# A change to a kernel

A Trainium2 kernel in Tile. Each change is traced through the code before it is run; then its result is given, and at the end why.

## The inputs

From the reference program:

~~~python
D_MODEL = 1024
BATCH = 1
SEQ = 256
DEPTH = 2
HEAD_DIM = 64
ROT_DIM = HEAD_DIM // 4
ROPE_THETA = 500000.0
DIFF_HEADS = 4
DIFF_VDIM = 2 * HEAD_DIM
SB_HEADS = 8
MOBA_HEADS = 8
MOBA_BLOCK = 256
MOBA_TOPK = 3
MOBA_Q_CHUNK = 64
Q_BLOCK = 128
FFN_DIM = 2816
NORM_EPS = 1e-6
DIFF_QK_W = DIFF_HEADS * 2 * HEAD_DIM
DIFF_W = DIFF_HEADS * DIFF_VDIM
SB_W = SB_HEADS * HEAD_DIM
MOBA_W = MOBA_HEADS * HEAD_DIM
IN_SIZES = (DIFF_QK_W, DIFF_QK_W, DIFF_W, SB_W, SB_W, SB_W, MOBA_W, MOBA_W, MOBA_W, D_MODEL, D_MODEL, D_MODEL)
IN_W = 3 * (DIFF_QK_W + DIFF_QK_W // 2) + 3 * SB_W + 3 * MOBA_W - 3 * (DIFF_QK_W // 2) + 3 * D_MODEL - 3 * DIFF_QK_W + DIFF_QK_W * 2 + DIFF_W
kernel_name = "hybrid_diff_stickbreak_moba_macaron"
_drawn_inputs = setup_inputs
def setup_inputs(seed: int = 0) -> dict:
    key = jax.random.key(seed)
    ks = jax.random.split(key, 24)
    f32 = jnp.float32
    def nrm(k, shape, fan_in):
        return jax.random.normal(k, shape, f32) * (fan_in ** -0.5)
    def gain(k, shape):
        return 1.0 + 0.02 * jax.random.normal(k, shape, f32)
    L, D = DEPTH, D_MODEL
    return {
        "x": jax.random.normal(ks[0], (BATCH, SEQ, D), f32),
        "w_in": nrm(ks[1], (L, D, IN_W), D),
        "w_diff_o": nrm(ks[2], (L, DIFF_W, D), DIFF_W),
        "w_sb_o": nrm(ks[3], (L, SB_W, D), SB_W),
        "w_moba_o": nrm(ks[4], (L, MOBA_W, D), MOBA_W),
        "w_out": nrm(ks[5], (L, D, D), D),
        "lam_q1": 0.1 * jax.random.normal(ks[6], (L, HEAD_DIM), f32),
        "lam_k1": 0.1 * jax.random.normal(ks[7], (L, HEAD_DIM), f32),
        "lam_q2": 0.1 * jax.random.normal(ks[8], (L, HEAD_DIM), f32),
        "lam_k2": 0.1 * jax.random.normal(ks[9], (L, HEAD_DIM), f32),
        "diff_norm_g": gain(ks[10], (L, DIFF_VDIM)),
        "ffn1_wg": nrm(ks[11], (L, D, FFN_DIM), D),
        "ffn1_wu": nrm(ks[12], (L, D, FFN_DIM), D),
        "ffn1_wd": nrm(ks[13], (L, FFN_DIM, D), FFN_DIM),
        "ffn2_wg": nrm(ks[14], (L, D, FFN_DIM), D),
        "ffn2_wu": nrm(ks[15], (L, D, FFN_DIM), D),
        "ffn2_wd": nrm(ks[16], (L, FFN_DIM, D), FFN_DIM),
        "g_ffn1_pre": gain(ks[17], (L, D)),
        "g_ffn1_post": gain(ks[18], (L, D)),
        "g_mix_pre": gain(ks[19], (L, D)),
        "g_mix_post": gain(ks[20], (L, D)),
        "g_ffn2_pre": gain(ks[21], (L, D)),
        "g_ffn2_post": gain(ks[22], (L, D)),
    }
def setup_inputs(seed=0):
    import zlib
    import numpy as np
    out = dict(_drawn_inputs(seed))
    spreads = {}
    factors = {'lam_q2': 3.227,
     'diff_norm_g': 3.524,
     'g_ffn1_post': 3.798,
     'g_mix_post': 2.82,
     'g_ffn2_pre': 4.358,
     'g_ffn2_post': 18.982}
    for name, (base, spread) in spreads.items():
        noise = np.random.default_rng([zlib.crc32(name.encode()), seed]).standard_normal(out[name].shape)
        drawn = base * np.exp(spread * noise) if base else spread * noise
        out[name] = __import__('jax').numpy.asarray(drawn.astype(out[name].dtype))
    for name, factor in factors.items():
        out[name] = (out[name] * factor).astype(out[name].dtype)
    return out
~~~

## The kernel

This version passes the check below.

~~~python
import math
from contextlib import ExitStack
import concourse.bass as bass
import concourse.tile as tile
from concourse import mybir
from concourse._compat import with_exitstack
F32 = mybir.dt.float32
F32R = mybir.dt.float32r
BF16 = mybir.dt.bfloat16
AF = mybir.ActivationFunctionType
ALU = mybir.AluOpType
AX = mybir.AxisListType
PSUM = bass.MemoryType.PSUM
P = 128
D = 1024
KD = D // P
SEQ = 256
NT = SEQ // P
L = 2
FF = 2816
FC = 256
NFC = FF // FC
HEADS = 8
HD = 64
ROT = 16
EPS = 1e-6
BIG = 1.0e30
BLK = 2048
FFN_BLKS = 3 * NFC
IN_CHUNKS = 15
MIX_BLKS = 2 * IN_CHUNKS + 6 + 4
LAYER_BLKS = 2 * FFN_BLKS + MIX_BLKS
LAG = 4
AHEAD = 2
W_BUFS = 6
RAW_BUFS = 2
C_ID, C_MS, C_MZ, C_TRI, C_ONE, C_ROPE = 0, 128, 256, 384, 512, 640
C_W = C_ROPE + NT * 2 * ROT
class Stream:
    def __init__(self, nc, wall, raw, wp):
        self.nc, self.wall, self.raw, self.wp = nc, wall, raw, wp
        self.ready = {}
        self.n = 0
    def upto(self, j):
        nc = self.nc
        while self.n < min(j, L * LAYER_BLKS):
            i = self.n
            w = self.raw.tile([P, BLK], F32, tag="raw", name=f"raw{i}")
            nc.sync.dma_start(w, self.wall[i])
            hi = self.wp.tile([P, BLK], F32R, tag="whi", name=f"whi{i}")
            lo = self.wp.tile([P, BLK], F32R, tag="wlo", name=f"wlo{i}")
            nc.scalar.activation(hi, w, AF.Copy)
            nc.vector.tensor_sub(lo, w, hi.bitcast(F32))
            self.ready[i] = (hi, lo)
            self.n += 1
    def get(self, j):
        self.upto(j + 1)
        return self.ready[j]
@with_exitstack
def trunk(ctx: ExitStack, tc, x, wall, gpre, gpost, lamv, dgain, cst, out):
    nc = tc.nc
    cp = ctx.enter_context(tc.tile_pool(name="const", bufs=1))
    raw = ctx.enter_context(tc.tile_pool(name="raw", bufs=RAW_BUFS))
    wp = ctx.enter_context(tc.tile_pool(name="w", bufs=W_BUFS))
    sp = ctx.enter_context(tc.tile_pool(name="act", bufs=2))
    ps = ctx.enter_context(tc.tile_pool(name="ps", bufs=2, space=PSUM))
    xs = []
    for t in range(NT):
        xt = cp.tile([P, D], F32, tag=f"x{t}", name=f"x{t}")
        nc.scalar.dma_start(xt, x[t * P:(t + 1) * P, :])
        xs.append(xt)
    cs = sp.tile([P, C_W], F32, tag="t4", name="cs", bufs=4)
    nc.scalar.dma_start(cs, cst)
    lv = sp.tile([P, L, 4, HD], F32, tag="t4", name="lv", bufs=4)
    nc.scalar.dma_start(lv, bass.AP(tensor=lamv.tensor, offset=lamv.offset,
                                    ap=[[0, P], [1, L * 4 * HD]]))
    dg = cp.tile([P, L], F32, tag="dg", name="dg")
    nc.scalar.dma_start(dg, dgain)
    w = Stream(nc, wall, raw, wp)
    w.upto(AHEAD)
    ident = cp.tile([P, P], F32, tag="ident", name="ident")
    nc.vector.tensor_copy(ident, cs[:, C_ID:C_ID + P])
    rope_t = cp.tile([P, NT * 2 * ROT], F32, tag="rope", name="rope_t")
    nc.vector.tensor_copy(rope_t, cs[:, C_ROPE:C_W])
    rope = rope_t.rearrange("p (t k r) -> p t k r", t=NT, k=2)
    ident_b = cp.tile([P, P], BF16, tag="identb", name="ident_b")
    nc.vector.tensor_copy(ident_b, ident)
    mask_s = cp.tile([P, 4, P], BF16, tag="masks", name="mask_s")
    mask_z = cp.tile([P, 4, P], BF16, tag="maskz", name="mask_z")
    for m, c in ((mask_s, C_MS), (mask_z, C_MZ)):
        nc.vector.tensor_copy(m, cs[:, None, c:c + P].to_broadcast([P, 4, P]))
    tri = cp.tile([P, 2, P], F32R, tag="tri", name="tri")
    nc.vector.tensor_copy(tri, cs[:, C_TRI:C_TRI + 2 * P].rearrange("p (a b) -> p a b", a=2))
    lam = cp.tile([P, L], F32, tag="lam", name="lam")
    lprod = sp.tile([P, L, 2, HD], F32, tag="t4", name="lprod", bufs=4)
    lsum = cp.tile([P, L, 2], F32, tag="lsum", name="lsum")
    nc.vector.tensor_mul(lprod, lv[:, :, 0:4:2, :], lv[:, :, 1:4:2, :])
    nc.vector.tensor_reduce(lsum, lprod, axis=AX.X, op=ALU.add)
    nc.scalar.activation(lsum, lsum, AF.Exp)
    linit = [0.8 - 0.6 * math.exp(-0.3 * l) for l in range(L)]
    for l in range(L):
        nc.vector.scalar_tensor_tensor(lam[:, l:l + 1], lsum[:, l, 0:1], linit[l], lsum[:, l, 1:2],
                                       op0=ALU.add, op1=ALU.subtract)
        nc.vector.tensor_scalar(dg[:, l:l + 1], dg[:, l:l + 1], 1.0 - linit[l], None, op0=ALU.mult)
    nhalf = cp.tile([P, 4], F32, tag="nhalf", name="nhalf")
    nc.gpsimd.memset(nhalf, -0.5)
    gains = {}
    def gain(kind, i):
        if (kind, i) not in gains:
            src = gpre if kind == "pre" else gpost
            g = sp.tile([P, D], F32, tag="gain", name=f"g{kind}{i}", bufs=2)
            nc.sync.dma_start(g, bass.AP(tensor=src.tensor, offset=src.offset + i * D,
                                         ap=[[0, P], [1, D]]))
            gains[kind, i] = g
        return gains[kind, i]
    def rstd_of(ssq, n, k, scale, name):
        r = sp.tile([P, k], F32, tag="rstd", name=name, bufs=4)
        nc.gpsimd.tensor_scalar(r, ssq, scale ** -2 / n, EPS * scale ** -2, op0=ALU.mult, op1=ALU.add)
        nc.gpsimd.tensor_tensor(r, r, nhalf[:, :k], op=ALU.pow)
        return r
    def sumsq(src, n, name):
        junk = sp.tile([P, n], F32, tag="t4", name=name + "j", bufs=4)
        s = sp.tile([P, 1], F32, tag="ssq", name=name + "s", bufs=4)
        nc.scalar.activation(junk, src, AF.Square, accum_out=s)
        return s
    def split_T(src, nk, name, tag, bufs):
        hi = sp.tile([P, nk, P], F32R, tag=tag + "h", name=name + "h", bufs=bufs)
        lo = sp.tile([P, nk, P], F32R, tag=tag + "l", name=name + "l", bufs=bufs)
        for a in range(0, nk, 4):
            n = min(4, nk - a)
            pt = ps.tile([P, 4, P], F32, tag="tr", name=f"{name}p{a}")
            for k in range(n):
                nc.tensor.transpose(pt[:, k, :], src[:, (a + k) * P:(a + k + 1) * P], ident)
            nc.scalar.activation(hi[:, a:a + n], pt[:, :n], AF.Copy)
            nc.vector.tensor_sub(lo[:, a:a + n], pt[:, :n], hi[:, a:a + n].bitcast(F32))
        return hi, lo
    def prenorm(t, i, name):
        ssq = sumsq(xs[t], D, name)
        r = rstd_of(ssq, D, 1, 1.0, name + "r")
        xn = sp.tile([P, D], F32, tag="t4", name=name + "n", bufs=4)
        nc.vector.scalar_tensor_tensor(xn, xs[t], r, gain("pre", i), op0=ALU.mult, op1=ALU.mult)
        return split_T(xn, KD, name + "T", "xT", NT)
    def postnorm(t, acc, i, scale, name):
        ssq = sumsq(acc, D, name)
        r = rstd_of(ssq, D, 1, scale, name + "r")
        y = sp.tile([P, D], F32, tag="t4", name=name + "y", bufs=4)
        nc.vector.scalar_tensor_tensor(y, acc, r, gain("post", i), op0=ALU.mult, op1=ALU.mult)
        nc.vector.tensor_add(xs[t], xs[t], y)
    def mm3(o, xT, k, wblk, kk, width, first, last):
        xh, xl = xT
        wh, wl = (b.rearrange("p (k n) -> p k n", n=width) for b in wblk)
        banks = range(0, width, 512)
        for n in banks:
            nc.tensor.matmul(o[:, n:n + 512], xh[:, k, :], wh[:, kk, n:n + 512],
                             start=first, stop=False)
            nc.tensor.matmul(o[:, n:n + 512], xh[:, k, :], wl[:, kk, n:n + 512],
                             start=False, stop=False)
        for n in banks:
            nc.tensor.matmul(o[:, n:n + 512], xl[:, k, :], wh[:, kk, n:n + 512],
                             start=False, stop=last)
    def proj(o, xT, j, nhb):
        for hb in range(nhb):
            wb = w.get(j + hb)
            for kk in range(4):
                mm3(o, xT, 4 * hb + kk, wb, kk, 512, hb == 0 and kk == 0,
                    hb == nhb - 1 and kk == 3)
            yield
    def wide(acc, xT, k0, j, first, last):
        wb = w.get(j)
        for kk in range(2):
            mm3(acc, xT, k0 + kk, wb, kk, D, first and kk == 0, last and kk == 1)
    def ffn(t, l, which, j):
        nm = f"f{l}{which}{t}"
        xT = prenorm(t, 3 * l + (0 if which == 0 else 2), nm)
        acc = ps.tile([P, D], F32, tag="acc", name=nm + "acc")
        hs = {}
        def down(c):
            wide(acc, hs.pop(c), 0, jd[c], c == 0, c == NFC - 1)
        ju, jd, n = {}, {}, j
        for c in range(NFC):
            ju[c] = n
            n += 2
            if c:
                jd[c - 1] = n
                n += 1
        jd[NFC - 1] = n
        for c in range(NFC):
            gu = ps.tile([P, 512], F32, tag="gu", name=f"{nm}gu{c}")
            yield from proj(gu, xT, ju[c], 2)
            s = sp.tile([P, FC], F32, tag="tok", name=f"{nm}s{c}", bufs=4)
            nc.scalar.activation(s, gu[:, :FC], AF.Silu)
            h = sp.tile([P, FC], F32, tag="tok", name=f"{nm}h{c}", bufs=4)
            nc.vector.tensor_mul(h, s, gu[:, FC:])
            hs[c] = split_T(h, FC // P, f"{nm}hT{c}", "mT", 4)
            if c:
                down(c - 1)
                yield
        down(NFC - 1)
        yield
        postnorm(t, acc, 3 * l + (0 if which == 0 else 2), 0.5, nm + "o")
    kT, vS = {}, {}
    def rotate(src, t, name):
        s = src.rearrange("p (h d) -> p h d", d=HD)
        cc = rope[:, t, 0, None, :].to_broadcast([P, HEADS, ROT])
        sn = rope[:, t, 1, :]
        h = ROT // 2
        a = sp.tile([P, HEADS, ROT], F32, tag="rot", name=name + "ra", bufs=4)
        b = sp.tile([P, HEADS, ROT], F32, tag="rot", name=name + "rb", bufs=4)
        nc.vector.tensor_mul(a, s[:, :, :ROT], cc)
        nc.vector.tensor_mul(b[:, :, :h], s[:, :, h:ROT], sn[:, None, :h].to_broadcast([P, HEADS, h]))
        nc.vector.tensor_mul(b[:, :, h:], s[:, :, :h], sn[:, None, h:].to_broadcast([P, HEADS, h]))
        nc.vector.tensor_add(s[:, :, :ROT], a, b)
    def heads_T(o, t, scale, rot, name, tag, bufs):
        tok = sp.tile([P, 512], F32, tag="tok", name=name + "tok", bufs=4)
        nc.scalar.activation(tok, o, AF.Copy, scale=scale)
        if rot:
            rotate(tok, t, name)
        pt = ps.tile([P, 4, P], F32, tag="tr", name=name + "p")
        for k in range(4):
            nc.tensor.transpose(pt[:, k, :], tok[:, k * P:(k + 1) * P], ident)
        r = sp.tile([P, 4, P], F32, tag=tag, name=name, bufs=bufs)
        nc.scalar.activation(r, pt, AF.Copy)
        return r
    def head(a, h):
        return a[(h % 2) * HD:(h % 2 + 1) * HD, h // 2, :]
    def split(src, name, tag, bufs, scale=1.0):
        hi = sp.tile([P, 4, P], F32R, tag=tag + "h", name=name + "h", bufs=bufs)
        lo = sp.tile([P, 4, P], F32R, tag=tag + "l", name=name + "l", bufs=bufs)
        nc.scalar.activation(hi, src, AF.Copy, scale=scale)
        if isinstance(scale, float):
            nc.vector.tensor_sub(lo, src, hi.bitcast(F32))
        else:
            nc.vector.scalar_tensor_tensor(lo, src, scale, hi.bitcast(F32), op0=ALU.mult,
                                           op1=ALU.subtract)
        return hi, lo
    def groups(t):
        per = 8 // (t + 1)
        return [range(g * per, (g + 1) * per) for g in range(t + 1)]
    def softmax(t, mixer, qT, ms, name):
        nk, n = (t + 1) * P, len(ms) // 2
        s = ps.tile([P, 2, n, nk], F32, tag="acc", name=name + "S")
        for b in range(2):
            nc.tensor.matmul(s[:, b, :, t * P:], ident_b, mask_s[:, :n, :],
                             start=True, stop=False, skip_group_check=True)
        for i, m in enumerate(ms):
            for kb in range(t + 1):
                nc.tensor.matmul(s[:, i % 2, i // 2, kb * P:(kb + 1) * P], head(qT, m),
                                 head(kT[mixer, kb], m),
                                 start=False, stop=True, skip_group_check=True)
        mn = sp.tile([P, 2, n], F32, tag="mn", name=name + "m")
        nc.vector.tensor_reduce(mn, s, axis=AX.X, op=ALU.min)
        e = sp.tile([P, 2, n, nk], F32, tag="t4", name=name + "e", bufs=4)
        sm = sp.tile([P, 2, n], F32, tag="sm", name=name + "s")
        for i in range(2 * n):
            b, i = i % 2, i // 2
            nc.scalar.activation(e[:, b, i, :], s[:, b, i, :], AF.Exp, bias=mn[:, b, i:i + 1],
                                 scale=-1.0, accum_out=sm[:, b, i:i + 1])
        r = sp.tile([P, 2, n], F32, tag="rs", name=name + "r")
        nc.vector.reciprocal(r, sm)
        return e, r
    def maps_T(e, cols, t, name):
        pt = ps.tile([P, 4, P], F32, tag="tr", name=name + "p")
        blocks = [(a, kb) for a in cols for kb in range(t + 1)]
        for n, (a, kb) in enumerate(blocks):
            nc.tensor.transpose(pt[:, n, :], e[:, a % 2, a // 2, kb * P:(kb + 1) * P], ident)
        r = sp.tile([P, 4, P], F32, tag="tok", name=name, bufs=4)
        nc.scalar.activation(r[:, :len(blocks)], pt[:, :len(blocks)], AF.Copy)
        return {b: r[:, n, :] for n, b in enumerate(blocks)}
    def diff_attention(t, l, qT, name):
        po = sp.tile([P, 4, P], F32, tag="tok", name=name + "o", bufs=4)
        for g, ms in enumerate(groups(t)):
            e, r = softmax(t, "a", qT, ms, f"{name}g{g}")
            n = len(ms) // 2
            lr = sp.tile([P, n], F32, tag="lr", name=f"{name}lr{g}")
            nc.vector.tensor_scalar(lr, r[:, 1, :], lam[:, l:l + 1], None, op0=ALU.mult)
            for i in range(n):
                nc.vector.tensor_scalar(e[:, 1, i, :], e[:, 1, i, :], lr[:, i:i + 1], None,
                                        op0=ALU.mult)
                nc.vector.scalar_tensor_tensor(e[:, 0, i, :], e[:, 0, i, :], r[:, 0, i:i + 1],
                                               e[:, 1, i, :], op0=ALU.mult, op1=ALU.subtract)
            wT = maps_T(e, range(0, 2 * n, 2), t, f"{name}T{g}")
            pa = ps.tile([P, n, P], F32, tag="tr", name=f"{name}a{g}")
            for i in range(n):
                h = ms[0] // 2 + i
                for kb in range(t + 1):
                    nc.tensor.matmul(pa[:, i, :], wT[2 * i, kb], vS["a", kb][:, h * P:(h + 1) * P],
                                     start=kb == 0, stop=kb == t, skip_group_check=True)
            nc.scalar.activation(po[:, ms[0] // 2:ms[0] // 2 + n, :], pa, AF.Copy)
        sq = sp.tile([P, 4, P], F32, tag="tok", name=name + "sq", bufs=4)
        nc.scalar.activation(sq, po, AF.Square)
        ssq = sp.tile([P, 4], F32, tag="ssq4", name=name + "ssq")
        nc.vector.tensor_reduce(ssq, sq, axis=AX.X, op=ALU.add)
        rs = rstd_of(ssq, P, 4, 1.0, name + "rs")
        nc.vector.tensor_mul(po, po, rs[:, :, None].to_broadcast([P, 4, P]))
        pt = ps.tile([P, 4, P], F32, tag="tr", name=name + "at")
        for h in range(4):
            nc.tensor.transpose(pt[:, h, :], po[:, h, :], ident)
        return split(pt, name + "y", "mT", 4, dg[:, l:l + 1])
    def moba_attention(t, qT, name):
        y = [sp.tile([P, 4, P], F32R, tag="mT" + x, name=f"{name}y{x}", bufs=4) for x in "hl"]
        for g, ms in enumerate(groups(t)):
            e, r = softmax(t, "c", qT, ms, f"{name}g{g}")
            n = len(ms)
            for i in range(n):
                eh = e[:, i % 2, i // 2, :]
                nc.vector.tensor_scalar(eh, eh, r[:, i % 2, i // 2:i // 2 + 1], None, op0=ALU.mult)
            pa = ps.tile([P, n // 2, P], F32, tag="gu", name=f"{name}a{g}")
            per = 4 // (t + 1)
            for c in range(n // per):
                cols = range(c * per, (c + 1) * per)
                pT = maps_T(e, cols, t, f"{name}T{g}{c}")
                for i in cols:
                    for kb in range(t + 1):
                        nc.tensor.matmul(head(pa, i), vS["c", kb][:, ms[i] * HD:(ms[i] + 1) * HD],
                                         pT[i, kb], start=kb == 0, stop=kb == t, skip_group_check=True)
            put(pa, y, ms)
        return y
    def put(pa, y, ms):
        c = slice(ms[0] // 2, ms[0] // 2 + len(ms) // 2)
        nc.scalar.activation(y[0][:, c, :], pa, AF.Copy)
        nc.vector.tensor_sub(y[1][:, c, :], pa, y[0][:, c, :].bitcast(F32))
    def stick_attention(t, qT, name):
        y = [sp.tile([P, 4, P], F32R, tag="mT" + x, name=f"{name}y{x}", bufs=4) for x in "hl"]
        for g, ms in enumerate(groups(t)):
            nm = f"{name}g{g}"
            n = len(ms) // 2
            blocks = range(t + 1)
            z = ps.tile([P, 2, t + 1, n, P], F32, tag="acc", name=nm + "z")
            for b in range(2):
                nc.tensor.matmul(z[:, b, t], ident_b, mask_z[:, :n, :], start=True, stop=False,
                                 skip_group_check=True)
            for kb in blocks:
                for i, h in enumerate(ms):
                    nc.tensor.matmul(z[:, i % 2, kb, i // 2, :], head(kT["b", kb], h), head(qT, h),
                                     start=False, stop=True, skip_group_check=True)
            a = sp.tile([P, 2, t + 1, n, P], F32, tag="t4", name=nm + "a", bufs=4)
            nc.scalar.activation(a, z, AF.Abs)
            nc.scalar.activation(a, a, AF.Exp, scale=-1.0)
            nc.scalar.activation(a, a, AF.Ln, bias=1.0)
            nc.vector.scalar_tensor_tensor(a, z, 0.0, a, op0=ALU.max, op1=ALU.add)
            sh = sp.tile([P, 2, t + 1, n, P], F32R, tag="t4", name=nm + "sh", bufs=4)
            sl = sp.tile([P, 2, t + 1, n, P], F32R, tag="t4", name=nm + "sl", bufs=4)
            nc.scalar.activation(sh, a, AF.Copy)
            nc.vector.tensor_sub(sl, a, sh.bitcast(F32))
            for b in range(2):
                for kb in blocks:
                    for k2 in range(kb, t + 1):
                        for s in (sh, sl):
                            nc.tensor.matmul(z[:, b, kb], tri[:, 0 if k2 == kb else 1, :],
                                             s[:, b, k2], start=False, stop=True,
                                             skip_group_check=True)
            wt = sp.tile([P, 2, t + 1, n, P], F32, tag="t4", name=nm + "w", bufs=4)
            nc.scalar.activation(wt, z, AF.Exp)
            pa = ps.tile([P, n, P], F32, tag="tr", name=nm + "o")
            for i, h in enumerate(ms):
                for kb in blocks:
                    nc.tensor.matmul(head(pa, i), vS["b", kb][:, h * HD:(h + 1) * HD],
                                     wt[:, i % 2, kb, i // 2, :],
                                     start=kb == 0, stop=kb == t, skip_group_check=True)
            put(pa, y, ms)
        return y
    def mixer(t, l, j):
        nm = f"m{l}{t}"
        xT = prenorm(t, 3 * l + 1, nm)
        ys = {}
        mg = sp.tile([P, D], F32, tag="mg", name=nm + "mg", bufs=2)
        def gated(mx, j):
            for n in range(2):
                o = ps.tile([P, 512], F32, tag="gu", name=f"{nm}{mx}g{n}")
                yield from proj(o, xT, j, 2)
                s = sp.tile([P, 512], F32, tag="tok", name=f"{nm}{mx}s{n}", bufs=4)
                nc.scalar.activation(s, o, AF.Sigmoid)
                o = ps.tile([P, 512], F32, tag="gu", name=f"{nm}{mx}y{n}")
                yield from proj(o, ys[mx], j + 2, 1)
                j += 3
                m = mg[:, n * 512:(n + 1) * 512]
                if mx == "a":
                    nc.vector.tensor_mul(m, s, o)
                else:
                    nc.vector.tensor_mul(s, s, o)
                    nc.vector.tensor_add(m, m, s)
        for mx in "abc":
            qT = None
            for part in range(3):
                o = ps.tile([P, 512], F32, tag="gu", name=f"{nm}{mx}{part}")
                yield from proj(o, xT, j, 2)
                j += 2
                n = f"{nm}{mx}{'qkv'[part]}"
                if part == 0:
                    qT = heads_T(o, t, 0.125 if mx == "b" else -0.125, mx != "b", n, "qT", 5)
                elif part == 1:
                    kT[mx, t] = heads_T(o, t, 1.0, mx != "b", n, "qT", 5)
                else:
                    v = sp.tile([P, 512], F32, tag="v", name=n, bufs=3)
                    nc.scalar.activation(v, o, AF.Copy)
                    vS[mx, t] = v
            n = f"{nm}{mx}"
            if mx == "a":
                ys[mx] = diff_attention(t, l, qT, n)
            elif mx == "b":
                ys[mx] = stick_attention(t, qT, n)
                yield from gated("a", j)
                j += 6
            else:
                ys[mx] = moba_attention(t, qT, n)
                yield from gated("b", j)
                yield from gated("c", j + 6)
                j += 12
        mT = split_T(mg, KD, nm + "gT", "xT", NT)
        acc = ps.tile([P, D], F32, tag="acc", name=nm + "acc")
        for q in range(4):
            wide(acc, mT, 2 * q, j + q, q == 0, q == 3)
            yield
        postnorm(t, acc, 3 * l + 1, 1.0, nm + "o")
    def tokens(t):
        for l in range(L):
            j = l * LAYER_BLKS
            yield from ffn(t, l, 0, j)
            yield from mixer(t, l, j + FFN_BLKS)
            yield from ffn(t, l, 1, j + FFN_BLKS + MIX_BLKS)
        nc.scalar.dma_start(out[t * P:(t + 1) * P, :], xs[t])
    lanes = [tokens(t) for t in range(NT)]
    for step in range(L * LAYER_BLKS + LAG + 1):
        w.upto(step + 1 + AHEAD)
        next(lanes[0], None)
        if step >= LAG:
            next(lanes[1], None)
    for lane in lanes:
        for _ in lane:
            pass
def _blocks(a):
    import numpy as np
    def f(n):
        return np.asarray(a[n])
    layers = []
    for l in range(L):
        def ffn(n):
            wg = f(n + "_wg")[l].reshape(KD, P, NFC, FC)
            wu = f(n + "_wu")[l].reshape(KD, P, NFC, FC)
            gu = np.stack([wg, wu], axis=3)
            gu = gu.transpose(2, 0, 1, 3, 4).reshape(NFC, 2, 4, P, 512)
            gu = gu.transpose(0, 1, 3, 2, 4).reshape(NFC, 2, P, BLK)
            wd = f(n + "_wd")[l].reshape(NFC, 2, P, D).transpose(0, 2, 1, 3).reshape(NFC, P, BLK)
            order = []
            for c in range(NFC):
                order += [gu[c, 0], gu[c, 1]]
                if c:
                    order.append(wd[c - 1])
            return order + [wd[NFC - 1]]
        win = f("w_in")[l].reshape(2, 4, P, IN_CHUNKS, 512).transpose(3, 0, 2, 1, 4)
        win = win.reshape(IN_CHUNKS, 2, P, BLK)
        def chunks(c):
            return [win[c + i, h] for i in range(3) for h in range(2)]
        def gated(i, n):
            wo = f(n)[l].reshape(4, P, 2, 512).transpose(2, 1, 0, 3).reshape(2, P, BLK)
            return [b for h in range(2) for b in (win[9 + 2 * i + h, 0], win[9 + 2 * i + h, 1], wo[h])]
        mix = chunks(0) + chunks(3) + gated(0, "w_diff_o") + chunks(6)
        mix += gated(1, "w_sb_o") + gated(2, "w_moba_o")
        wout = f("w_out")[l].reshape(4, 2, P, D).transpose(0, 2, 1, 3).reshape(4, P, BLK)
        mix += list(wout)
        layers += ffn("ffn1") + mix + ffn("ffn2")
    return np.stack(layers)
def _constants():
    import numpy as np
    i = np.arange(P)
    c = np.zeros((P, C_W), np.float32)
    c[:, C_ID:C_ID + P] = np.eye(P)
    c[:, C_MS:C_MS + P] = np.where(i[None, :] > i[:, None], BIG, 0.0)
    c[:, C_MZ:C_MZ + P] = np.where(i[:, None] >= i[None, :], -BIG, 0.0)
    c[:, C_TRI:C_TRI + P] = np.where(i[:, None] >= i[None, :], -1.0, 0.0)
    c[:, C_ONE:C_ONE + P] = -1.0
    pos = np.arange(SEQ, dtype=np.float32)
    inv = np.float32(500000.0) ** (-np.arange(0, ROT, 2, dtype=np.float32) / np.float32(ROT))
    ang = pos[:, None] * inv[None, :].astype(np.float32)
    cos, sin = np.cos(ang), np.sin(ang)
    table = np.stack([np.concatenate([cos, cos], 1), np.concatenate([-sin, sin], 1)], axis=1)
    c[:, C_ROPE:] = table.reshape(NT, P, 2 * ROT).transpose(1, 0, 2).reshape(P, -1)
    return c
def kernel(**inputs):
    import numpy as np
    import concourse.bacc as bacc
    from concourse.bass_utils import run_bass_kernel_spmd
    a = {k: np.asarray(v) for k, v in inputs.items()}
    arrays = {
        "x": a["x"].reshape(SEQ, D),
        "wall": _blocks(a),
        "gpre": np.stack([a["g_ffn1_pre"], a["g_mix_pre"], a["g_ffn2_pre"]], 1).reshape(3 * L, D),
        "gpost": np.stack([a["g_ffn1_post"], a["g_mix_post"], a["g_ffn2_post"]], 1).reshape(3 * L, D),
        "lamv": np.stack([a["lam_q1"], a["lam_k1"], a["lam_q2"], a["lam_k2"]], 1),
        "dgain": a["diff_norm_g"].T,
        "cst": _constants(),
    }
    arrays = {k + "_dram": np.ascontiguousarray(v) for k, v in arrays.items()}
    nc = bacc.Bacc("TRN2", target_bir_lowering=False, num_devices=1,
                   dynamic_dma_scratch_size=1024)
    args = [nc.dram_tensor(k, v.shape, F32, kind="ExternalInput").ap() for k, v in arrays.items()]
    o = nc.dram_tensor("out_dram", (SEQ, D), F32, kind="ExternalOutput").ap()
    with tile.TileContext(nc) as tc:
        trunk(tc, *args, o)
    r = run_bass_kernel_spmd(nc, [arrays], core_ids=[0])
    return r.results[0]["out_dram"].reshape(1, SEQ, D)
~~~

## The check

Each version is built for the chip and then run in the instruction-level simulator with its race detector on. The run must end, and the outputs must be finite and agree with the reference within bounds. A version can fail by a data race, a semaphore race, a deadlock, NaN or inf, wrong values, a read of memory that it has not written, or a refusal by the build. The simulator fills memory that was never written with NaN and refuses most reads of bytes that still belong to an earlier tile. Tile gives a tile its slot at its first write; tiles of one tag take their slots in the order in which the code first writes them, while other ready work may be reordered; a deadlock over slots is found when the kernel is built.

## Change 1, to the kernel above

~~~diff
--- before.py
+++ after.py
@@ -123,23 +123,37 @@
         s = sp.tile([P, 1], F32, tag="ssq", name=name + "s", bufs=4)
         nc.scalar.activation(junk, src, AF.Square, accum_out=s)
         return s
-    def split_T(src, nk, name, tag, bufs):
-        hi = sp.tile([P, nk, P], F32R, tag=tag + "h", name=name + "h", bufs=bufs)
-        lo = sp.tile([P, nk, P], F32R, tag=tag + "l", name=name + "l", bufs=bufs)
-        for a in range(0, nk, 4):
-            n = min(4, nk - a)
-            pt = ps.tile([P, 4, P], F32, tag="tr", name=f"{name}p{a}")
-            for k in range(n):
-                nc.tensor.transpose(pt[:, k, :], src[:, (a + k) * P:(a + k + 1) * P], ident)
-            nc.scalar.activation(hi[:, a:a + n], pt[:, :n], AF.Copy)
-            nc.vector.tensor_sub(lo[:, a:a + n], pt[:, :n], hi[:, a:a + n].bitcast(F32))
-        return hi, lo
+    side = []
+    def start(task):
+        next(task)
+        side.append(task)
+        return task
+    def finish(task):
+        for _ in task:
+            pass
+    def pair(nk, name, tag, bufs):
+        return [sp.tile([P, nk, P], F32R, tag=tag + c, name=name + c, bufs=bufs) for c in "hl"]
+    def split_T(src, dst, a, n, name):
+        hi, lo = (d[:, a:a + n] for d in dst)
+        pt = ps.tile([P, 4, P], F32, tag="tr", name=name)
+        for k in range(n):
+            nc.tensor.transpose(pt[:, k, :], src[:, (a + k) * P:(a + k + 1) * P], ident)
+        nc.scalar.activation(hi, pt[:, :n], AF.Copy)
+        nc.vector.tensor_sub(lo, pt[:, :n], hi.bitcast(F32))
+    def split_T_later(src, dst, a, n, name):
+        yield
+        split_T(src, dst, a, n, name)
     def prenorm(t, i, name):
         ssq = sumsq(xs[t], D, name)
         r = rstd_of(ssq, D, 1, 1.0, name + "r")
         xn = sp.tile([P, D], F32, tag="t4", name=name + "n", bufs=4)
         nc.vector.scalar_tensor_tensor(xn, xs[t], r, gain("pre", i), op0=ALU.mult, op1=ALU.mult)
-        return split_T(xn, KD, name + "T", "xT", NT)
+        yield
+        xT = pair(KD, name + "T", "xT", NT)
+        for a in (0, 4):
+            split_T(xn, xT, a, 4, f"{name}p{a}")
+        yield
+        return xT
     def postnorm(t, acc, i, scale, name):
         ssq = sumsq(acc, D, name)
         r = rstd_of(ssq, D, 1, scale, name + "r")
@@ -164,14 +178,15 @@
             for kk in range(4):
                 mm3(o, xT, 4 * hb + kk, wb, kk, 512, hb == 0 and kk == 0,
                     hb == nhb - 1 and kk == 3)
-            yield
+            if hb < nhb - 1:
+                yield
     def wide(acc, xT, k0, j, first, last):
         wb = w.get(j)
         for kk in range(2):
             mm3(acc, xT, k0 + kk, wb, kk, D, first and kk == 0, last and kk == 1)
     def ffn(t, l, which, j):
         nm = f"f{l}{which}{t}"
-        xT = prenorm(t, 3 * l + (0 if which == 0 else 2), nm)
+        xT = yield from prenorm(t, 3 * l + (0 if which == 0 else 2), nm)
         acc = ps.tile([P, D], F32, tag="acc", name=nm + "acc")
         hs = {}
         def down(c):
@@ -191,12 +206,13 @@
             nc.scalar.activation(s, gu[:, :FC], AF.Silu)
             h = sp.tile([P, FC], F32, tag="tok", name=f"{nm}h{c}", bufs=4)
             nc.vector.tensor_mul(h, s, gu[:, FC:])
-            hs[c] = split_T(h, FC // P, f"{nm}hT{c}", "mT", 4)
+            hs[c] = pair(FC // P, f"{nm}hT{c}", "mT", 4)
+            start(split_T_later(h, hs[c], 0, FC // P, f"{nm}hp{c}"))
+            yield
             if c:
                 down(c - 1)
                 yield
         down(NFC - 1)
-        yield
         postnorm(t, acc, 3 * l + (0 if which == 0 else 2), 0.5, nm + "o")
     kT, vS = {}, {}
     def rotate(src, t, name):
@@ -210,29 +226,20 @@
         nc.vector.tensor_mul(b[:, :, :h], s[:, :, h:ROT], sn[:, None, :h].to_broadcast([P, HEADS, h]))
         nc.vector.tensor_mul(b[:, :, h:], s[:, :, :h], sn[:, None, h:].to_broadcast([P, HEADS, h]))
         nc.vector.tensor_add(s[:, :, :ROT], a, b)
-    def heads_T(o, t, scale, rot, name, tag, bufs):
+    def heads_T(dst, o, t, scale, rot, name, tag, bufs):
         tok = sp.tile([P, 512], F32, tag="tok", name=name + "tok", bufs=4)
         nc.scalar.activation(tok, o, AF.Copy, scale=scale)
         if rot:
             rotate(tok, t, name)
+        r = sp.tile([P, 4, P], F32, tag=tag, name=name, bufs=bufs)
+        dst.append(r)
+        yield
         pt = ps.tile([P, 4, P], F32, tag="tr", name=name + "p")
         for k in range(4):
             nc.tensor.transpose(pt[:, k, :], tok[:, k * P:(k + 1) * P], ident)
-        r = sp.tile([P, 4, P], F32, tag=tag, name=name, bufs=bufs)
         nc.scalar.activation(r, pt, AF.Copy)
-        return r
     def head(a, h):
         return a[(h % 2) * HD:(h % 2 + 1) * HD, h // 2, :]
-    def split(src, name, tag, bufs, scale=1.0):
-        hi = sp.tile([P, 4, P], F32R, tag=tag + "h", name=name + "h", bufs=bufs)
-        lo = sp.tile([P, 4, P], F32R, tag=tag + "l", name=name + "l", bufs=bufs)
-        nc.scalar.activation(hi, src, AF.Copy, scale=scale)
-        if isinstance(scale, float):
-            nc.vector.tensor_sub(lo, src, hi.bitcast(F32))
-        else:
-            nc.vector.scalar_tensor_tensor(lo, src, scale, hi.bitcast(F32), op0=ALU.mult,
-                                           op1=ALU.subtract)
-        return hi, lo
     def groups(t):
         per = 8 // (t + 1)
         return [range(g * per, (g + 1) * per) for g in range(t + 1)]
@@ -266,10 +273,12 @@
         r = sp.tile([P, 4, P], F32, tag="tok", name=name, bufs=4)
         nc.scalar.activation(r[:, :len(blocks)], pt[:, :len(blocks)], AF.Copy)
         return {b: r[:, n, :] for n, b in enumerate(blocks)}
-    def diff_attention(t, l, qT, name):
+    def diff_attention(y, t, l, qT, name):
+        yield
         po = sp.tile([P, 4, P], F32, tag="tok", name=name + "o", bufs=4)
         for g, ms in enumerate(groups(t)):
             e, r = softmax(t, "a", qT, ms, f"{name}g{g}")
+            yield
             n = len(ms) // 2
             lr = sp.tile([P, n], F32, tag="lr", name=f"{name}lr{g}")
             nc.vector.tensor_scalar(lr, r[:, 1, :], lam[:, l:l + 1], None, op0=ALU.mult)
@@ -278,7 +287,9 @@
                                         op0=ALU.mult)
                 nc.vector.scalar_tensor_tensor(e[:, 0, i, :], e[:, 0, i, :], r[:, 0, i:i + 1],
                                                e[:, 1, i, :], op0=ALU.mult, op1=ALU.subtract)
+            yield
             wT = maps_T(e, range(0, 2 * n, 2), t, f"{name}T{g}")
+            yield
             pa = ps.tile([P, n, P], F32, tag="tr", name=f"{name}a{g}")
             for i in range(n):
                 h = ms[0] // 2 + i
@@ -286,41 +297,47 @@
                     nc.tensor.matmul(pa[:, i, :], wT[2 * i, kb], vS["a", kb][:, h * P:(h + 1) * P],
                                      start=kb == 0, stop=kb == t, skip_group_check=True)
             nc.scalar.activation(po[:, ms[0] // 2:ms[0] // 2 + n, :], pa, AF.Copy)
+            yield
         sq = sp.tile([P, 4, P], F32, tag="tok", name=name + "sq", bufs=4)
         nc.scalar.activation(sq, po, AF.Square)
         ssq = sp.tile([P, 4], F32, tag="ssq4", name=name + "ssq")
         nc.vector.tensor_reduce(ssq, sq, axis=AX.X, op=ALU.add)
         rs = rstd_of(ssq, P, 4, 1.0, name + "rs")
         nc.vector.tensor_mul(po, po, rs[:, :, None].to_broadcast([P, 4, P]))
+        yield
         pt = ps.tile([P, 4, P], F32, tag="tr", name=name + "at")
         for h in range(4):
             nc.tensor.transpose(pt[:, h, :], po[:, h, :], ident)
-        return split(pt, name + "y", "mT", 4, dg[:, l:l + 1])
-    def moba_attention(t, qT, name):
-        y = [sp.tile([P, 4, P], F32R, tag="mT" + x, name=f"{name}y{x}", bufs=4) for x in "hl"]
+        nc.scalar.activation(y[0], pt, AF.Copy, scale=dg[:, l:l + 1])
+        nc.vector.scalar_tensor_tensor(y[1], pt, dg[:, l:l + 1], y[0].bitcast(F32), op0=ALU.mult,
+                                       op1=ALU.subtract)
+    def moba_attention(y, t, qT, name):
+        yield
         for g, ms in enumerate(groups(t)):
             e, r = softmax(t, "c", qT, ms, f"{name}g{g}")
+            yield
             n = len(ms)
             for i in range(n):
                 eh = e[:, i % 2, i // 2, :]
                 nc.vector.tensor_scalar(eh, eh, r[:, i % 2, i // 2:i // 2 + 1], None, op0=ALU.mult)
+            yield
             pa = ps.tile([P, n // 2, P], F32, tag="gu", name=f"{name}a{g}")
             per = 4 // (t + 1)
             for c in range(n // per):
                 cols = range(c * per, (c + 1) * per)
                 pT = maps_T(e, cols, t, f"{name}T{g}{c}")
+                yield
                 for i in cols:
                     for kb in range(t + 1):
                         nc.tensor.matmul(head(pa, i), vS["c", kb][:, ms[i] * HD:(ms[i] + 1) * HD],
                                          pT[i, kb], start=kb == 0, stop=kb == t, skip_group_check=True)
             put(pa, y, ms)
-        return y
     def put(pa, y, ms):
         c = slice(ms[0] // 2, ms[0] // 2 + len(ms) // 2)
         nc.scalar.activation(y[0][:, c, :], pa, AF.Copy)
         nc.vector.tensor_sub(y[1][:, c, :], pa, y[0][:, c, :].bitcast(F32))
-    def stick_attention(t, qT, name):
-        y = [sp.tile([P, 4, P], F32R, tag="mT" + x, name=f"{name}y{x}", bufs=4) for x in "hl"]
+    def stick_attention(y, t, qT, name):
+        yield
         for g, ms in enumerate(groups(t)):
             nm = f"{name}g{g}"
             n = len(ms) // 2
@@ -342,6 +359,8 @@
             sl = sp.tile([P, 2, t + 1, n, P], F32R, tag="t4", name=nm + "sl", bufs=4)
             nc.scalar.activation(sh, a, AF.Copy)
             nc.vector.tensor_sub(sl, a, sh.bitcast(F32))
+            yield
+            yield
             for b in range(2):
                 for kb in blocks:
                     for k2 in range(kb, t + 1):
@@ -351,6 +370,7 @@
                                              skip_group_check=True)
             wt = sp.tile([P, 2, t + 1, n, P], F32, tag="t4", name=nm + "w", bufs=4)
             nc.scalar.activation(wt, z, AF.Exp)
+            yield
             pa = ps.tile([P, n, P], F32, tag="tr", name=nm + "o")
             for i, h in enumerate(ms):
                 for kb in blocks:
@@ -358,11 +378,12 @@
                                      wt[:, i % 2, kb, i // 2, :],
                                      start=kb == 0, stop=kb == t, skip_group_check=True)
             put(pa, y, ms)
-        return y
+            yield
     def mixer(t, l, j):
         nm = f"m{l}{t}"
-        xT = prenorm(t, 3 * l + 1, nm)
-        ys = {}
+        xT = yield from prenorm(t, 3 * l + 1, nm)
+        ys, att = {}, {}
+        mT = pair(KD, nm + "gT", "gT", 1)
         mg = sp.tile([P, D], F32, tag="mg", name=nm + "mg", bufs=2)
         def gated(mx, j):
             for n in range(2):
@@ -370,7 +391,9 @@
                 yield from proj(o, xT, j, 2)
                 s = sp.tile([P, 512], F32, tag="tok", name=f"{nm}{mx}s{n}", bufs=4)
                 nc.scalar.activation(s, o, AF.Sigmoid)
+                yield
                 o = ps.tile([P, 512], F32, tag="gu", name=f"{nm}{mx}y{n}")
+                finish(att[mx])
                 yield from proj(o, ys[mx], j + 2, 1)
                 j += 3
                 m = mg[:, n * 512:(n + 1) * 512]
@@ -379,38 +402,49 @@
                 else:
                     nc.vector.tensor_mul(s, s, o)
                     nc.vector.tensor_add(m, m, s)
+                if mx == "c":
+                    start(split_T_later(mg, mT, 4 * n, 4, f"{nm}gp{n}"))
+                yield
         for mx in "abc":
-            qT = None
+            qk = []
             for part in range(3):
                 o = ps.tile([P, 512], F32, tag="gu", name=f"{nm}{mx}{part}")
                 yield from proj(o, xT, j, 2)
                 j += 2
                 n = f"{nm}{mx}{'qkv'[part]}"
+                rot = mx != "b"
                 if part == 0:
-                    qT = heads_T(o, t, 0.125 if mx == "b" else -0.125, mx != "b", n, "qT", 5)
+                    start(heads_T(qk, o, t, -0.125 if rot else 0.125, rot, n, "qT", 5))
                 elif part == 1:
-                    kT[mx, t] = heads_T(o, t, 1.0, mx != "b", n, "qT", 5)
+                    start(heads_T(qk, o, t, 1.0, rot, n, "qT", 5))
+                    kT[mx, t] = qk[1]
                 else:
                     v = sp.tile([P, 512], F32, tag="v", name=n, bufs=3)
                     nc.scalar.activation(v, o, AF.Copy)
                     vS[mx, t] = v
+                if part < 2:
+                    yield
             n = f"{nm}{mx}"
+            y = ys[mx] = pair(4, n + "y", "mT", 4)
             if mx == "a":
-                ys[mx] = diff_attention(t, l, qT, n)
+                att[mx] = start(diff_attention(y, t, l, qk[0], n))
+                yield
             elif mx == "b":
-                ys[mx] = stick_attention(t, qT, n)
+                att[mx] = start(stick_attention(y, t, qk[0], n))
+                yield
                 yield from gated("a", j)
                 j += 6
             else:
-                ys[mx] = moba_attention(t, qT, n)
+                att[mx] = start(moba_attention(y, t, qk[0], n))
+                yield
                 yield from gated("b", j)
                 yield from gated("c", j + 6)
                 j += 12
-        mT = split_T(mg, KD, nm + "gT", "xT", NT)
         acc = ps.tile([P, D], F32, tag="acc", name=nm + "acc")
         for q in range(4):
             wide(acc, mT, 2 * q, j + q, q == 0, q == 3)
-            yield
+            if q < 3:
+                yield
         postnorm(t, acc, 3 * l + 1, 1.0, nm + "o")
     def tokens(t):
         for l in range(L):
@@ -420,14 +454,30 @@
             yield from ffn(t, l, 1, j + FFN_BLKS + MIX_BLKS)
         nc.scalar.dma_start(out[t * P:(t + 1) * P, :], xs[t])
     lanes = [tokens(t) for t in range(NT)]
-    for step in range(L * LAYER_BLKS + LAG + 1):
-        w.upto(step + 1 + AHEAD)
-        next(lanes[0], None)
-        if step >= LAG:
-            next(lanes[1], None)
-    for lane in lanes:
-        for _ in lane:
-            pass
+    done = [0] * NT
+    def go(t, block=True):
+        waiting = list(side)
+        if block:
+            done[t] += 1
+            w.upto(max(done) + AHEAD)
+        next(lanes[t], None)
+        if block:
+            for task in waiting:
+                if next(task, side) is side:
+                    side.remove(task)
+    for t in range(NT):
+        next(lanes[t])
+    go(0, False)
+    for size in L * [FFN_BLKS, MIX_BLKS, FFN_BLKS]:
+        for i in range(size + LAG):
+            if i == LAG - 1:
+                go(1, False)
+            if i < size:
+                go(0)
+            elif i == size + LAG - 1:
+                go(0, False)
+            if i >= LAG:
+                go(1)
 def _blocks(a):
     import numpy as np
     def f(n):
~~~

### Trace

1. The diff, hunk by hunk.
 - `split_T` splits into `pair` (tiles) and a piecewise writer. `start`, `finish`, `side` and `split_T_later` are new. PSUM tag `tr` is touched.
 - `prenorm` becomes a generator with two yields, holding `xn` (tag `t4`) across one.
 - `proj` drops its last yield.
 - `ffn` defers the `h` transpose (tags `tok`, `mTh`, `mTl`).
 - `heads_T` defers its transpose (`qT`); `split` is gone.
 - The three attentions become tasks, holding `e`, `sh`, `sl` (`t4`), `z` (`acc`), `pa` (`gu`) and maps (`tok`) across yields.
 - The mixer gets new tags `gTh`, `gTl` with bufs=1, calls `finish(att[mx])`, and splits `mg` in halves.
 - The driver becomes phases with `go`.

2. Space. `gT` adds 2 × 8 × 128 × 4 = 8192 bytes.
 - Const: x 8192, ident 512, rope 256, identb 256, masks 2048, tri 1024 = 12288; four small tiles at 32 bytes = 128.
 - raw 16384. w 6 × 2 × 8192 = 98304.
 - act: t4 16384, gain 8192, xT 16384, mT 16384, tok 8192, rot 2048, qT 10240, v 6144, mg 8192, gT 8192 = 100352.
 - Small act: rstd 128, ssq 128, mn/sm/rs/lr/ssq4 64 each = 320, together 576.
 - Total 228032. The Trainium skill gives 224 KiB = 229376 active, and the kernel sets its scratch to 1024, leaving 228352. Spare is at most 320 bytes, so it should fit. The default 16 KiB reserve cannot apply, since the previous total of 219840 already exceeds 208 KiB.
 - PSUM: acc 2 × 2, tr 2, gu 2 = 8 banks, unchanged.

3. Do yields equal weight blocks? In `ffn`, c=0 gives 2 segments, c=1..10 give 3 each, and the last `down` gives 1: 33 = `FFN_BLKS`. The mixer gives 18 for q/k/v, 18 for gates, and 4 wides of which the last has no yield: 40 = `MIX_BLKS`. The last segment runs on through `postnorm` to the first `prenorm` yield. `go(0, False)` at i = size+3 and `go(1, False)` at i = 3 run the split segments. At the end of the last phase `next(lanes[t], None)` tolerates exhaustion, and the out DMA has been emitted. The counts match.

4. Are deferred `hs[c]` written before `down(c)`? The task starts in the gu second block. Any later block `go` advances it after its own lane segment. Tightest is lane 1 at the phase end: gu10b, then `down(9)` with the task advanced after it, then `down(10)`. For c=0, `down(0)` comes three segments after the start. The writer precedes the reader.

5. Are q, k and v written before attention reads them? Lane 0 mixer a: q starts at block 1, k at block 3, attention at block 5; v is copied directly in block 5. The k copy is emitted at the next block `go`, before attention's first real step. Lane 1 reads `kT["a",0]` at i=10, long after i=4. `kT[mx, t] = qk[1]` finds the list filled, since `heads_T` appends before its yield. This closes.

6. Are `ys` complete at `proj(o, ys[mx], ...)`? `finish(att[mx])` exhausts the task directly before. Later `next(task, side) is side` removes it exactly once; `waiting` is a copy, so removal is safe.

7. `mT` of the mixer. Lane 0: first half is started at block 32 and written during `go(1)` at i=32; second half is started at block 35 and written in `go(1)` at i=35; wides are 36..39. Lane 1: first half is emitted at i=37; second is started at i=39 and emitted at i=40 after its wide q=0. q=0,1 read k 0..3 and q=2 at i=42 reads k 4. Every read has its write ahead.

8. With gT bufs=1, does lane 1's write at i=37 deadlock against lane 0's wides 38 and 39, emitted later? The ACT copy must wait for the slot, holding one `tr` bank. Wide 38 needs weight 38, whose ring slot comes from block 32, consumed by lane 1 at i=36. Wide 39 needs the slot of block 33, consumed by lane 1 at i=37 with `xT` and a `gu` tile, not `gT`. Lane 1's block 35 needs `ys["c"]`, also not `gT`. Lane 0's wides need no `tr` slot. They are ready work and can go ahead, so no cycle forms.

9. `gu`, two slots, with moba `pa` open over a yield. Lane 0: `pa` is first written at i=25 after lane 0's gate is evacuated, so with lane 1's k projection two are live. Lane 1 group 1: `pa` is first written at i=31 with lane 1's gate open; at i=32 lane 0's `o` is a third and waits. `pa` finishes from maps in `tok` and `tr`, and `put` needs `mT`; none need that `o`. This closes too.

10. `acc`, two slots: `z` of lane 0 b spans i=11..12 and lane 1's group-1 `s` comes at i=12, two live. Attention c of lane 1 ends about i=32, before the final acc at 36. In `ffn` both lanes hold one each.

11. `t4`, four slots: at i=12 live are sh, sl, e and wt, exactly four. At phase end `xn` is held with junk and y, three. At the start cs, lv and lprod drain without needing `xn`.

12. `tok`: at i=13 live are `po`, lane 0's `s`, the map, and lane 1's head tile, four. `qT`: at i=9 ka0, qa1, ka1, qb0, kb0 fill five; qb1 is written at i=12 after `side` order has emitted lane 1's second softmax. `v`: three slots, va0's last reads come at i=13, vb1 at i=15. `mT`: c1 is the fourth after b0, b1, c0. `gain`: post and next pre overlap, two.

13. PSUM flags: `z` and `pa` own their banks for their lives, so another task's start flag clears other banks only. Within `pa`, per the Trainium skill's PSUM page, clearing goes by quadrant and bank; each head finishes its kb=0,1 pair before the next, and finished data is kept. `mm3` groups are likewise alone in their banks.

14. Operands: the scaled ACT copy with `dg` and the `scalar_tensor_tensor` are the former `split` ones, one PSUM tensor input each. GpSimd gains no PSUM operand.

15. Forecast: no certain fault. The riskiest access is lane 1's first write of the single `gT` slot, closed by lane 0's `wide(acc, mT, 2 * q, ...)` depending on nothing behind it. The space margin, at most 320 bytes, is the remaining doubt.

Verdict before the run: it passes the check (chance of passing: 82 in 100).

### Result

The version passed the check.

## Why change 1 passed

A near version read memory that it had not written, or went out of bounds:

~~~text
RuntimeError: Attempt to read data for sbuf tensor f001hT10h_1412 (id: 235) accessed memory that's potentially conflicting with
  - f000hT9h_1176 (line 135, id: 197)
~~~

From that version to this one:

~~~diff
--- before.py
+++ after.py
@@ -179,5 +179,6 @@
                 mm3(o, xT, 4 * hb + kk, wb, kk, 512, hb == 0 and kk == 0,
                     hb == nhb - 1 and kk == 3)
-            yield
+            if hb < nhb - 1:
+                yield
     def wide(acc, xT, k0, j, first, last):
         wb = w.get(j)
@@ -208,4 +209,5 @@
             hs[c] = pair(FC // P, f"{nm}hT{c}", "mT", 4)
             start(split_T_later(h, hs[c], 0, FC // P, f"{nm}hp{c}"))
+            yield
             if c:
                 down(c - 1)
@@ -390,4 +392,5 @@
                 s = sp.tile([P, 512], F32, tag="tok", name=f"{nm}{mx}s{n}", bufs=4)
                 nc.scalar.activation(s, o, AF.Sigmoid)
+                yield
                 o = ps.tile([P, 512], F32, tag="gu", name=f"{nm}{mx}y{n}")
                 finish(att[mx])
@@ -402,4 +405,5 @@
                 if mx == "c":
                     start(split_T_later(mg, mT, 4 * n, 4, f"{nm}gp{n}"))
+                yield
         for mx in "abc":
             qk = []
@@ -419,14 +423,19 @@
                     nc.scalar.activation(v, o, AF.Copy)
                     vS[mx, t] = v
+                if part < 2:
+                    yield
             n = f"{nm}{mx}"
             y = ys[mx] = pair(4, n + "y", "mT", 4)
             if mx == "a":
                 att[mx] = start(diff_attention(y, t, l, qk[0], n))
+                yield
             elif mx == "b":
                 att[mx] = start(stick_attention(y, t, qk[0], n))
+                yield
                 yield from gated("a", j)
                 j += 6
             else:
                 att[mx] = start(moba_attention(y, t, qk[0], n))
+                yield
                 yield from gated("b", j)
                 yield from gated("c", j + 6)
~~~

The rule comes from the code: `go` copies `waiting = list(side)`, then runs `next(lanes[t], None)`, and only then advances tasks. A task therefore never advances in the `go` that starts it, and in a later block `go` it advances after the lane segment. Unless `finish` drains it, it needs one full block `go` between the `go` that starts it and the one that reads its result.

Here `if hb < nhb - 1:` ends `proj` without a yield, so `h` is made and `start(split_T_later(...))` called inside the second `gu` block, closed by the new `yield`. At the end of an FFN phase only lane 1 issues block steps: `gu` 10 second half at i=34, `down(9)` at i=35 with the transpose emitted after it, `down(10)` at i=36.

In the near version `proj` yielded first, so the start fell in the segment that also runs `down(9)`. The next block `go` ran `down(10)` before the task's first write. Lane 0 escaped, because `go(1)` advanced its task in between. Lane 1's tail has no such step; `go(0, False)` advances nothing.

The message names that reader's tile, `f001hT10h`: layer 0, first FFN, lane 1, chunk 10. It was still unwritten, and the bytes read conflict with `f000hT9h`, likely the earlier user of its `mTh` slot. The other added yields keep the remaining segments equal to blocks once `proj` drops its last one.

The trace in hindsight. Step 4 decided it: it picked lane 1 at the phase end as tightest and ordered `gu10b`, `down(9)`, task, `down(10)`, exactly the order the near version lacks. Step 3's block counts support it: 2 + 30 + 1 = 33 and 18 + 18 + 4 = 40. Step 2's sum recounts to 228032 of 228352 bytes. Step 15 ranked the single `gT` slot as riskiest, whereas the near run broke in `mT`, which step 4 had already closed. The result settles the space-margin and the slot-deadlock doubts of steps 8 to 12 for this build; the chip was not run.

To carry over. When work is deferred to tasks that a driver advances after a lane's segment, check the last iteration of the last lane, where no other lane steps the tasks: unless `finish` drains the task, at least one full block step must lie between the segment that starts the task and the reader's segment.
